# A change to a kernel

A Trainium2 kernel in Tile. Each change is traced through the code before it is run; then its result is given, and at the end why.

## The inputs

From the reference program:

~~~python
D_MODEL = 1024
BATCH = 1
SEQ = 2048
DEPTH = 1
MIX_WIDTH = D_MODEL
HEAD_DIM = 64
ATTN_WIDTH = MIX_WIDTH // 2
ATTN_HEADS = ATTN_WIDTH // HEAD_DIM
SGU_WIDTH = MIX_WIDTH - ATTN_WIDTH
SGU_GROUP_DIM = 64
SGU_GROUPS = SGU_WIDTH // SGU_GROUP_DIM
SGU_CHUNK = 128
DILATED_PATTERNS = ((128, 1), (512, 4), (2048, 16))
BLOCK_Q = 128
ROPE_THETA = 500000.0
ROT_DIM = HEAD_DIM // 4
ROT_HALF = ROT_DIM // 2
D_FF = ((8 * D_MODEL // 3 + 255) // 256) * 256
IN_PROJ_WIDTH = 3 * ATTN_WIDTH + 2 * SGU_WIDTH
RMS_EPS = 1e-6
LN_EPS = 1e-5
kernel_name = "hymba_dilated_attn_gmlp_sandwich_block"
_drawn_inputs = setup_inputs
def setup_inputs(seed: int = 0) -> dict:
    key = jax.random.key(seed)
    ks = jax.random.split(key, 20)
    f32 = jnp.float32
    def nrm(k, shape, scale):
        return jax.random.normal(k, shape, f32) * scale
    def gain(k, width):
        return 1.0 + 0.05 * jax.random.normal(k, (DEPTH, width), f32)
    x = jax.random.normal(ks[0], (BATCH, SEQ, D_MODEL), f32)
    offsets = jax.random.randint(ks[1], (BATCH, 1), 0, 4096, dtype=jnp.int32)
    positions = (jnp.arange(SEQ, dtype=jnp.int32)[None, :] + offsets).astype(jnp.int32)
    return {
        "x": x,
        "positions": positions,
        "pre_mix_norm": gain(ks[2], D_MODEL),
        "w_in": nrm(ks[3], (DEPTH, D_MODEL, IN_PROJ_WIDTH), D_MODEL ** -0.5),
        "sgu_ln_gain": gain(ks[4], SGU_WIDTH),
        "sgu_ln_bias": nrm(ks[5], (DEPTH, SGU_WIDTH), 0.02),
        "sgu_w_spatial": nrm(ks[6], (DEPTH, SGU_GROUPS, SGU_CHUNK, SGU_CHUNK), 0.5 * SGU_CHUNK ** -0.5),
        "sgu_b_spatial": 1.0 + nrm(ks[7], (DEPTH, SGU_GROUPS, SGU_CHUNK), 0.1),
        "attn_out_norm": gain(ks[8], ATTN_WIDTH),
        "sgu_out_norm": gain(ks[9], SGU_WIDTH),
        "w_out": nrm(ks[10], (DEPTH, MIX_WIDTH, D_MODEL), MIX_WIDTH ** -0.5),
        "post_mix_norm": gain(ks[11], D_MODEL),
        "pre_ffn_norm": gain(ks[12], D_MODEL),
        "w_gate": nrm(ks[13], (DEPTH, D_MODEL, D_FF), D_MODEL ** -0.5),
        "w_up": nrm(ks[14], (DEPTH, D_MODEL, D_FF), D_MODEL ** -0.5),
        "w_down": nrm(ks[15], (DEPTH, D_FF, D_MODEL), D_FF ** -0.5),
        "post_ffn_norm": gain(ks[16], D_MODEL),
    }
def setup_inputs(seed=0):
    import zlib
    import numpy as np
    out = dict(_drawn_inputs(seed))
    spreads = {}
    factors = {'sgu_ln_gain': 6.077, 'sgu_ln_bias': 32.533}
    for name, (base, spread) in spreads.items():
        noise = np.random.default_rng([zlib.crc32(name.encode()), seed]).standard_normal(out[name].shape)
        drawn = base * np.exp(spread * noise) if base else spread * noise
        out[name] = __import__('jax').numpy.asarray(drawn.astype(out[name].dtype))
    for name, factor in factors.items():
        out[name] = (out[name] * factor).astype(out[name].dtype)
    return out
~~~

## The kernel

This version passes the check below. Parts that the changes do not touch are left out, as marked.

~~~python
from contextlib import ExitStack
from itertools import islice
import numpy as np
import concourse.bass as bass
import concourse.tile as tile
from concourse import mybir
from concourse.masks import make_identity
F32 = mybir.dt.float32
F32R = mybir.dt.float32r
I32 = mybir.dt.int32
AF = mybir.ActivationFunctionType
ALU = mybir.AluOpType
PSUM = bass.MemoryType.PSUM
DRAM = bass.MemoryType.DRAM
P = 128
SEQ = 2048
DM = 1024
NM = 4
TB = 512
NH = 8
HD = 64
DFF = 2816
NFF = DFF // P
NG = NFF // 2
PROD = (1, 2, 5, 6, 3, 7, 4)
KT = DM // P
# ... lines 27 to 32 left out
    for _ in range(n):
# ... lines 34 to 39 left out
def shape_constants():
# ... lines 41 to 53 left out
    freq = np.float32(500000.0) ** (-np.arange(0, 16, 2, dtype=np.float32) / np.float32(16))
    fcol = np.repeat(freq, 16)[:, None]
    t4 = np.concatenate([m2.T, m2.T, m1.T, m0.T], axis=1)
# ... lines 57 to 62 left out
W_RAW = 3
HP_W = 1000
HP_E = 1000
HP_Q = 200
HP_O = 100
HP_P = -20
# ... lines 69 to 83 stand in the diff
F_RAW = 4
F_SUM = 6
# ... lines 86 to 96 left out
class Body:
    def __init__(self, tc, ctx, t):
        self.tc, self.nc, self.ctx, self.t = tc, tc.nc, ctx, t
        self.const = ctx.enter_context(tc.tile_pool(name="const", bufs=1))
        self.dram = ctx.enter_context(tc.tile_pool(name="scr", bufs=1, space=DRAM))
# ... lines 102 to 104 left out
        self.psv = self.early.enter_context(tc.tile_pool(name="psv", bufs=2, space=PSUM))
        self.tiny = ctx.enter_context(tc.tile_pool(name="tiny", bufs=1))
        self.wp = ctx.enter_context(tc.tile_pool(name="wp", bufs=1))
        self.wr = self.early.enter_context(tc.tile_pool(name="wr", bufs=1))
        d = self.dram
        self.kT = [[d.tile([512, TB], F32, name=f"kT{m}_{s}") for s in range(2)] for m in range(NM)]
        self.qT = [[d.tile([512, TB], F32, name=f"qT{m}_{s}") for s in range(2)] for m in range(NM)]
        self.vD = [d.tile([NH, TB, P], F32, name=f"vD{m}") for m in range(NM)]
        self.wc = [[d.tile([P, 512], F32, name=f"wc{c}_{k}") for k in range(KT)] for c in range(5)]
# ... lines 114 to 118 left out
        self.fD = [d.tile([NFF, P, TB], F32, name=f"fD{m}") for m in range(2)]
        self.fS = [[d.tile([P, TB], F32, name=f"fS{i}_{g}") for g in range(NG)] for i in range(8)]
        self.tS = [[d.tile([P, TB], F32, name=f"tS{i}_{g}") for g in range(NG)] for i in range(8)]
        self.rR = [d.tile([TB], F32, name=f"rR{m}") for m in range(NM)]
        self.aT = [d.tile([4, P, TB], F32, name=f"aT{m}") for m in range(NM)]
        self.sT = [d.tile([4, P, TB], F32, name=f"sT{m}") for m in range(NM)]
        self.x1 = [d.tile([TB, DM], F32, name=f"x1_{m}") for m in range(NM)]
        self.hD = d.tile([KT, 2, P, TB], F32, name="hD")
        self.rA = [d.tile([2 * TB], F32, name=f"rA{x}") for x in range(2)]
    def dma(self, out, in_):
        if out.dtype == F32R:
            out = out.bitcast(F32)
# ... lines 131 to 136 stand in the diff
        y = self.tiny.tile([parts, n], F32, name=name + "_y", tag="rs_y", bufs=5, padded_shape=[P, 32])
        w = self.tiny.tile([parts, n], F32, name=name + "_w", tag="rs_w", bufs=2, padded_shape=[P, 32])
# ... lines 139 to 141 left out
        for _ in range(3):
# ... lines 143 to 146 left out
    def wtile(self, src, perm=False, shape=None, save=None, pool=None, bufs=None):
        nc = self.nc
        pool, bufs = (pool, bufs) if pool else (self.wp, W_SPL)
        raw = self.wr.tile([P, 512], F32, name="w_raw", tag="w_raw", bufs=W_RAW)
        hi = pool.tile([P, 512], F32R, name="w_hi", tag="w_hi", bufs=bufs)
        lo = pool.tile([P, 512], F32R, name="w_lo", tag="w_lo", bufs=bufs)
        dst = raw if shape is None else raw.rearrange("p (a b) -> p a b", a=shape)
        self.dma(dst, src)
        if perm:
            rv = raw.rearrange("p (h a d) -> p a h d", h=8, a=8)
            hv = hi.rearrange("p (a h d) -> p a h d", h=8, a=8)
            lv = lo.rearrange("p (a h d) -> p a h d", h=8, a=8)
        else:
            rv, hv, lv = raw, hi, lo
        with self.tc.high_priority(HP_W):
# ... lines 162 to 168 stand in the diff
        hi = self.wp.tile([P, 512], F32R, name="w_hi", tag="w_hi", bufs=W_SPL)
        lo = self.wp.tile([P, 512], F32R, name="w_lo", tag="w_lo", bufs=W_SPL)
        self.dma(raw, src)
        self.dma(lo, saved)
        with self.tc.high_priority(HP_W):
            if perm:
                self.nc.scalar.copy(hi.rearrange("p (a h d) -> p a h d", h=8, a=8),
                                    raw.rearrange("p (h a d) -> p a h d", h=8, a=8))
            else:
                self.nc.scalar.copy(hi, raw)
        return hi, lo
    def group(self, nk, load, mms, evac, tail=2):
        nc = self.nc
        banks = [self.psd.tile([P, 512], F32, name="d", tag="d") for _ in range(4)]
# ... lines 183 to 192 left out
        ws = [load(k) for k in range(nk - tail, nk)]
        for b in range(4):
            for k in range(nk - tail, nk):
                emit(k, ws[k - nk + tail], b)
            with self.tc.high_priority(HP_E):
# ... lines 198 to 243 left out
        for src, dst in ((s, self.sinD), (c, self.cosD)):
            self.dma(dst.rearrange("i (g t) -> (i g) t", t=P), src)
    def spatial(self, pool):
# ... lines 247 to 253 left out
        for half in range(2):
# ... lines 255 to 258 left out
            lo = wsl[:, 4 * half:4 * half + 4, :].rearrange("p g i -> p (g i)")
            nc.scalar.copy(h, ps)
            nc.vector.tensor_tensor(lo, ps, h.bitcast(F32), ALU.subtract)
        self.wsD = self.dram.tile([P, 2, 8, P], F32, name="wsD")
        self.dma(self.wsD[:, 0], wsh)
        self.dma(self.wsD[:, 1], wsl)
    def prep(self, src, pool, tag, gcol, hi, lo, r=None, first=False):
# ... lines 266 to 288 left out
        for n in range(2):
# ... lines 290 to 293 left out
            for kt in range(4 * n, 4 * n + 4):
# ... lines 295 to 300 left out
                nc.vector.scalar_tensor_tensor(lo[kt], ps, g, hi[kt].bitcast(F32), ALU.mult, ALU.subtract)
                yield
    def stats(self, m, pool):
        nc = self.nc
        ss = self.tiny.tile([P, 2, 4], F32, name="ss", tag="ss", bufs=4)
        for n in range(2):
            for j in range(4):
                xr = pool.tile([P, 512], F32, name="xst", tag="xst", bufs=2)
                self.dma(xr, self.t["x"][0, m * TB + j * P:m * TB + (j + 1) * P, 512 * n:512 * n + 512])
                nc.scalar.activation(self.junk, xr, AF.Square, accum_out=ss[:, n, j:j + 1])
# ... lines 311 to 315 left out
    def ip_load(self, c):
        first, self.seen[c] = not self.seen[c], True
        w_in = self.t["w_in"][0].rearrange("(k p) c -> k p c", p=P)
        if not first:
            return lambda k: self.wcached(w_in[k, :, c * 512:(c + 1) * 512], self.wc[c][k], c < 2)
        return lambda k: self.wtile(w_in[k, :, c * 512:(c + 1) * 512], save=self.wc[c][k])
    def ip_load2(self, c, pool):
        self.seen[c] = True
        w_in = self.t["w_in"][0].rearrange("(k p) c -> k p c", p=P)
        kept = {}
        def load(k):
# ... lines 327 to 333 stand in the diff
        self.h[m] = [[pool.tile([P, TB], F32R, name=n, tag=n, bufs=KT) for _ in range(KT)] for n in ("hh", "hl")]
        return self.h[m]
    def ip_start(self, m, pool, first=False):
        hh, hl = self.ip_tiles(m, pool)
        yield from self.prep(self.t["x"][0, m * TB:(m + 1) * TB], self.ip, ("big", 4), 0, hh, hl, self.r0[m], first)
# ... lines 339 to 351 stand in the diff
        def mms(k, w, b):
            s = slice(b * P, (b + 1) * P)
# ... lines 354 to 361 left out
    def rotary(self, m, pool, tabs, n=1):
        rows = slice(m * TB, (m + 1) * TB)
        cs = pool.tile([P, TB], F32, name="cs", tag="cs", bufs=n)
        sn = pool.tile([P, TB], F32, name="sn", tag="sn", bufs=n)
        for half in range(2):
            for dst, src in ((cs, self.cosD), (sn, self.sinD)):
                self.dma(dst[64 * half:64 * half + 64], src[:, rows].unsqueeze(0).broadcast_to([8, 8, TB]))
        tabs[m] = cs, sn
    def ip_kq(self, m, sec, load, tabs):
        nc, pool, v = self.nc, self.ip, self.nc.vector
        scr = (self.qT, self.kT)[sec][m]
        def evac(b, ps):
            cs, sn = tabs[m]
            oh = pool.tile([P, TB], F32R, name="io", tag="io", bufs=4)
            ol = pool.tile([P, TB], F32R, name="io", tag="io", bufs=4)
            ohv, olv, src = self.s4(oh), self.s4(ol), self.i4(ps)
            if b == 0:
# ... lines 379 to 382 left out
                v.tensor_tensor(w, ps, cs, ALU.mult)
                v.tensor_tensor(w, w, u, ALU.add)
# ... lines 385 to 392 stand in the diff
        def evac(b, ps):
            pv = ps.rearrange("p (h e d) -> p h e d", h=4, e=2)
            for e in range(2):
# ... lines 396 to 402 stand in the diff
        tabs = {}
        self.rotary(m, self.ip, tabs)
# ... lines 405 to 407 left out
    def ip_su(self, m):
# ... lines 409 to 416 left out
        def evac_s(b, ps):
# ... lines 418 to 424 left out
            vh, vl = (pool.tile([P, 4, 512], F32R, name=n, tag="big", bufs=4) for n in ("vh", "vl"))
# ... lines 426 to 432 left out
        def evac_u(b, ps):
            if b == 0:
                part["ug"] = pool.tile([P, 4, 512], F32, name="ug", tag="big", bufs=4)
            nc.scalar.activation(part["ug"][:, b, :], ps, AF.Gelu)
        yield from self.group(KT, self.ip_load(3), self.tok(m), evac_u)
    def ip_gate(self, m):
# ... lines 439 to 446 stand in the diff
            ps = self.psq.tile([P, 512], F32, name="qk", tag="qk")
            for gg in range(2):
# ... lines 449 to 451 left out
                nc.tensor.matmul(o, ws[:, 0, g, :], vh[:, :, c], start=True, stop=False)
                nc.tensor.matmul(o, ws[:, 0, g, :], vl[:, :, c], start=False, stop=False)
                nc.tensor.matmul(o, ws[:, 1, g, :], vh[:, :, c], start=False, stop=True)
# ... lines 455 to 466 left out
        for _ in range(GATE_LAG):
            yield
        for ft in range(4):
            ps = self.psq.tile([P, 512], F32, name="qk", tag="qk")
            for j in range(4):
# ... lines 472 to 478 stand in the diff
        return ap.rearrange("p (r i) -> p i r", r=4)
    @staticmethod
# ... lines 481 to 486 left out
    def stacks(self, x, h):
        nc, pool = self.nc, self.ap
        nkm = 2 * (x + 1)
        def rows(scr):
            return scr.rearrange("(a h d) t -> h a d t", a=8, h=8)[h]
        qs = pool.tile([P, 4, 2, P], F32R, name="qs", tag="qs", bufs=1)
        ql = pool.tile([P, 4, 2, P], F32R, name="ql", tag="ql", bufs=1)
        ks = [pool.tile([P, TB], F32R, name="ks", tag="ks", bufs=4) for _ in range(nkm)]
        for mm in range(2):
            q = self.qT[2 * x + mm]
            for dst, src in ((qs[0:64], q[0]), (qs[64:128], q[0]), (ql[0:64], q[1]), (ql[64:128], q[1])):
                self.dma(dst[:, :, mm, :], rows(src))
        for m in range(nkm):
            for s in range(2):
                self.dma(ks[m][64 * s:64 * s + 64, :], rows(self.kT[m][s]))
        nf = 7 * x
        k1 = pool.tile([P, 8 + x, P], F32R, name="k1", tag="k1", bufs=1, padded_shape=[P, 9, P])
        for m in range(nf // 4, nkm):
            lo = max(nf, 4 * m)
            n = 4 * m + 4 - lo
            nc.gpsimd.tensor_copy(k1[:, lo - nf:lo - nf + n, :].rearrange("p j (r i) -> p j r i", r=4),
                                  ks[m].rearrange("p (r j i) -> p j r i", r=4, j=4)[:, 4 - n:4])
        return ks, k1, nf, qs, ql
    def values(self, x, h):
        pool = self.ap
        nkm = 2 * (x + 1)
        v4 = [pool.tile([P, 4, P], F32R, name="v4", tag="v4", bufs=4) for _ in range(nkm)]
        n0 = 0 if x == 0 else 7
        v1t = pool.tile([P, 8 * (x + 1) - n0, P], F32R, name="v1", tag="v1", bufs=1, padded_shape=[P, 9, P])
        v1 = {n: v1t[:, n - n0, :] for n in range(n0, 8 * (x + 1))}
        for m in range(nkm):
            self.dma(v4[m].rearrange("p r d -> p (r d)"), self.vD[m][h].rearrange("(i r) d -> i (r d)", r=4))
            lo = max(n0, 4 * m)
            cnt = 4 * m + 4 - lo
            if cnt > 0:
                src = self.vD[m][h].rearrange("(j i r) d -> r i j d", r=4, i=32)
                for r in range(4):
                    self.dma(v1t[32 * r:32 * r + 32, lo - n0:lo - n0 + cnt, :], src[r, :, 4 - cnt:4])
        return v4, v1
# ... lines 526 to 534 left out
            v.tensor_tensor(red[0:n], red[0:n], oth[0:n], op)
        return red
# ... lines 537 to 543 stand in the diff
            o = u[1][1] * 256 + u[1][2] * 128
            return a[:, o:o + u[2]]
# ... lines 546 to 567 left out
    def scores(self, x, h, st):
        nc, v, pool = self.nc, self.nc.vector, self.ap
        ks, k1, nf, qs, ql = self.stacks(x, h)
# ... lines 571 to 573 left out
        n0 = 8 * x
# ... lines 575 to 587 left out
        for n in range(max(0, n0 - 1), n0 + 8):
            kq = n - n0
            lo, hi = max(kq, 0), min(kq + 2, 8)
# ... lines 591 to 606 left out
        for us, cm in tiles:
# ... lines 608 to 610 left out
            with self.tc.high_priority(HP_Q):
                for u in us:
                    o = self.uview(u, ps, off)
                    if u[1][0] == "p":
                        n0 = u[1][1]
                        if wide(us, u):
                            o, n0 = ps[:, off:off + 256].rearrange("p (r c) -> p r c", r=4), n0 - 1
# ... lines 618 to 647 left out
    def mix(self, x, h, st, pair):
        nc, v, pool = self.nc, self.nc.vector, self.ap
        tiles, S, macc = st.pop(h)
        v4, v1 = self.values(x, h)
# ... lines 652 to 659 left out
        a1 = pool.tile([P, 1024], F32, name="a1", tag="a1", bufs=1)
        if h % 2 == 0:
            pair["at"] = pool.tile([P, 1024], F32, name="at", tag="at", bufs=1)
            pair["un"] = pool.tile([P, 1024], F32, name="un2", tag="un2", bufs=1)
            pair["rb"] = pool.tile([P, 1024], F32, name="rb", tag="rb", bufs=1)
        at, un2, rb = pair["at"], pair["un"], pair["rb"]
        seen = set()
        cnt = 0
        for phase in range(2):
            sel = [(us, s) for (us, cm), s in zip(tiles, S) if (cm is None) == (phase == 1)]
            banks = [self.psv.tile([P, 512], F32, name="pv", tag="pv") for _ in range(2)]
# ... lines 671 to 681 left out
            def pv(us, ph, pl, phase=phase, banks=banks, first=first, last=last):
                nonlocal cnt
                off = 0
                for u in us:
# ... lines 686 to 690 left out
                    else:
                        parts = []
                        for b in (0, 1):
                            lo, hi = max(u[1][1], 4 * b), min(u[1][2], 4 * b + 4)
# ... lines 695 to 707 left out
            for us, s in sel:
# ... lines 709 to 727 left out
                todo.append((us, ph, pl))
# ... lines 729 to 733 left out
            for b in range(2):
# ... lines 735 to 738 left out
                else:
# ... lines 740 to 742 left out
                    v.tensor_tensor(at[A, c].rearrange("p (i r) -> p r i", r=4),
# ... lines 744 to 748 left out
        dd = self.dram.tile([1024], F32, name=f"dd{x}_{h}")
        self.to_row(red[0:32], dd, "dn")
        self.dma(rb[A], dd.partition_broadcast(64))
        if h % 2 == 1:
            for mm in range(2):
                c = slice(512 * mm, 512 * mm + 512)
# ... lines 755 to 761 stand in the diff
                nc.scalar.activation(un2, at, AF.Square)
                v.tensor_tensor(self.ssq[x], self.ssq[x], un2, ALU.add)
        yield
    def attn_norm(self, x):
        red = self.lanes(self.ssq[x], ALU.add, "an")
# ... lines 767 to 774 stand in the diff
        nc, pool = self.nc, self.ap
# ... lines 776 to 783 stand in the diff
            for dst, src in ((qs[0:64], q[0]), (qs[64:128], q[0]), (ql[0:64], q[1]), (ql[64:128], q[1])):
                self.dma(dst[:, :, mm, :], rows(src))
# ... lines 786 to 801 stand in the diff
            cnt = 4 * m + 4 - lo
            if cnt > 0:
# ... lines 804 to 810 stand in the diff
            us = [("s", r, mm, 2 * x + mm + 1) for mm in range(2)]
            out += [us] if x == 0 else [[u] for u in us]
        for u in range(4):
            out.append([("p", 8 * x + n, max(8 * x + n - 1, 0)) for n in (2 * u, 2 * u + 1)])
        return out
    def tq_scores(self, x, ld, units, md, h2):
        nc, v, pool = self.nc, self.nc.vector, self.ap
        qs, ql, q1, ks = ld[:4]
        M, D = md
        ps = self.psq.tile([P, 512], F32, name="qk", tag="qk")
# ... lines 821 to 827 stand in the diff
                    w = n * P
                    left = [t[:, r, mm, :] for t in (qs, ql)]
                    prods = [(ps[:, off:off + w].rearrange("p (m i) -> p m i", i=P), ks[:, 0:n, r * P:(r + 1) * P])]
                    mask, c = self.tq[:, 512 - w:512], (2 * r + mm) * 4 + 2 * h2 + 1
                else:
                    _, n, k0 = u
                    left = [t[:, n - 8 * x, :] for t in q1]
                    w = (n + 1 - k0) * P
                    o = ps[:, off:off + w].rearrange("p (j r i) -> p r j i", r=4, i=32)
                    kv = ks.rearrange("p m (r j i) -> p m r j i", r=4, j=4)
# ... lines 838 to 841 left out
                    mask, c = self.tq[:, 768 - w:768], (n - 8 * x) * 4 + 2 * h2
# ... lines 843 to 845 left out
                todo.append((off, w, mask, c))
# ... lines 847 to 853 left out
    def tq_turn(self, x, units, s, ld):
        nc, v, pool = self.nc, self.nc.vector, self.ap
        v4, v1 = ld[4:]
# ... lines 857 to 860 left out
        elif units[0][0] == "s":
            _, r, mm, n = units[0]
            blocks = [(m, m) for m in range(n)]
            prods = [(v4[m][:, r, :], m * P, 128, ("s", r, mm)) for m in range(n)]
        else:
            (_, na, ka), (_, nb, kb) = units
            blocks, prods, c, src = [], [], 0, 0
            if ka < na:
                blocks.append((0, 0))
                prods.append((v1[ka], 0, 128, ("p", na, 1)))
                c, src = 1, 1
            blocks += [(src, ("m", c, 0)), (src + 1, ("m", c, 1)), (src + 2, c + 2)]
            prods += [(v1[na], c * P, 256, ("p", na, 2)), (v1[nb], (c + 2) * P, 128, ("p", nb, 1))]
        w = len(blocks) * P
        tp = self.psq.tile([P, 512], F32, name="qk", tag="qk")
        with self.tc.high_priority(HP_T):
            for src, dst in blocks:
                i = s[:, src * P:(src + 1) * P]
                if isinstance(dst, int):
                    nc.tensor.transpose(tp[:, dst * P:(dst + 1) * P], i, self.ident)
                else:
                    o = tp[:, dst[1] * P:dst[1] * P + 256].rearrange("p (r n i) -> p r n i", r=4, n=2)
                    nc.tensor.transpose(o[:, :, dst[2], :], i.rearrange("p (r i) -> p r i", r=4), self.ident)
# ... lines 884 to 888 left out
    def tq_heads(self, x):
# ... lines 890 to 892 left out
        ns = sum(b[0][0] == "s" for b in banks)
        loads, weights, stat, outs = {}, {}, {}, {}
        def a_step(i):
            h, b = divmod(i, nb)
# ... lines 897 to 905 stand in the diff
            if h % 2 == 0:
                outs[h // 2] = [pool.tile([P, 4, 2, P], F32, name=n, tag=n, bufs=1) for n in ("a1", "un")]
            return outs[h // 2]
        def pv(i, todo, acc):
            h, b = divmod(i, nb)
            prods, ph, pl = todo
            near = b >= ns
            lst = acc.setdefault((h, near), [self.psv.tile([P, 512], F32, name="pv", tag="pv") for _ in range(2)])
            for vv, c, w, (kind, at, n) in prods:
                if kind == "s":
                    k, lo = at // 2, (at % 2) * 256 + n * P if w == 128 else (at % 2) * 256
                    o = lst[k][:, lo:lo + w]
                    mine = [o, ph[:, c:c + w], pl[:, c:c + w]]
                else:
                    q = at - 8 * x
# ... lines 921 to 927 left out
                with self.tc.high_priority(HP_P):
                    nc.tensor.matmul(mine[0], vv, mine[1], start=first, stop=False, skip_group_check=True)
                    nc.tensor.matmul(mine[0], vv, mine[2], start=False, stop=left[key] == 0, skip_group_check=True)
            if b in (ns - 1, nb - 1):
                A, B = (slice(0, 64), slice(64, 128)) if h % 2 == 0 else (slice(64, 128), slice(0, 64))
                dst = tiles(h)[int(near)] if not near else outs[h // 2][1]
# ... lines 934 to 953 left out
        for i in range(n):
# ... lines 955 to 963 left out
            if i >= PV_LAG and (i - PV_LAG) % (2 * nb) == 2 * nb - 1:
                wait.append([T_END, self.tq_merge(x, (i - PV_LAG) // (2 * nb), stat, outs)])
# ... lines 966 to 974 left out
        drain(self.tq_merge(x, NH // 2 - 1, stat, outs))
# ... lines 976 to 981 left out
    def tq_merge(self, x, pr, stat, outs):
        nc, v, pool = self.nc, self.nc.vector, self.ap
        M, D = stat.pop(pr)
        a1, un = outs.pop(pr)
        T = pool.tile([P, 2, 32], F32, name="tqT", tag="tqT", bufs=1)
# ... lines 987 to 999 stand in the diff
        E = pool.tile([32, 2, 2, 32], F32, name="tqE", tag="tqE", bufs=1)
        v.tensor_tensor(mn, C[:, 0, :, 0:32], C[:, 1, :, 0:32], ALU.min)
        for t in range(2):
            v.tensor_tensor(W[:, t], mn, C[:, t, :, 0:32], ALU.subtract)
        nc.scalar.activation(W, W, AF.Exp)
        for t in range(2):
            v.tensor_tensor(E[:, t], W[:, t], C[:, t, :, 32:64], ALU.mult)
        v.tensor_tensor(mn, E[:, 0], E[:, 1], ALU.add)
        v.reciprocal(mn, mn)
        for t in range(2):
# ... lines 1010 to 1021 stand in the diff
        for half in range(2):
            z = slice(2 * half, 2 * half + 2)
            v.tensor_tensor(a1[:, z], a1[:, z], wb[0][:, z], ALU.mult)
            v.tensor_tensor(un[:, z], un[:, z], wb[1][:, z], ALU.mult)
# ... lines 1026 to 1032 stand in the diff
            sq = a1.rearrange("p r m i -> p (r m i)")
            nc.scalar.activation(sq, at, AF.Square)
            v.tensor_tensor(self.ssq[x], self.ssq[x], sq, ALU.add)
        yield
    def ff_pools(self, pool, apool, ypool, xr):
        self.fp, self.fa, self.yp, self.xr = pool, apool, ypool, xr
    def out_rows(self, m, n_k, load, ops, res, gain, dst, keep):
        nc, v, pool = self.nc, self.nc.vector, self.fp
        y = [self.yp.tile([P, 4, 512], F32, name="y", tag="y", bufs=2) for _ in range(2)]
        ss = self.tiny.tile([P, 2, 4], F32, name="ssy", tag="ssy", bufs=3)
        grow = []
        for n in range(2):
            g = pool.tile([P, 512], F32, name="grow", tag="grow", bufs=1)
            self.dma(g, self.t[gain][0, 512 * n:512 * n + 512].partition_broadcast(P))
            grow.append(g)
        if keep:
# ... lines 1049 to 1055 stand in the diff
                xs[i] = self.xr[0].tile([P, 512], F32, name="xr", tag=self.xr[1], bufs=self.xr[2])
                self.dma(xs[i], res[j * P:(j + 1) * P, 512 * n:512 * n + 512])
        def row(i, r):
# ... lines 1059 to 1065 stand in the diff
        for n in range(2):
            def evac(b, ps, n=n):
# ... lines 1068 to 1070 left out
        for i in range(ahead):
# ... lines 1072 to 1084 left out
        yield
    def out_proj(self, m):
# ... lines 1087 to 1097 stand in the diff
                    self.dma(raw, self.aT[m][kt])
                    v.tensor_tensor(raw, raw, rb, ALU.mult)
                    g = self.gT[:, 8 + kt:9 + kt]
                    nc.scalar.activation(ah[kt], raw, AF.Copy, scale=g)
                    v.scalar_tensor_tensor(al[kt], raw, g, ah[kt].bitcast(F32), ALU.mult, ALU.subtract)
                else:
                    self.dma(raw, self.sT[m][kt - 4])
                    nc.scalar.copy(ah[kt], raw)
                    v.tensor_tensor(al[kt], raw, ah[kt].bitcast(F32), ALU.subtract)
# ... lines 1107 to 1114 left out
    def ffn_prep(self, m):
        pool = self.fp
        ah = [self.fa.tile([P, TB], F32R, name="ah", tag="ah", bufs=KT) for _ in range(KT)]
        al = [self.fa.tile([P, TB], F32R, name="al", tag="al", bufs=KT) for _ in range(KT)]
        self.act = ah, al
        yield from self.prep(self.x1[m], self.fa, ("xs", 1), 16, ah, al, self.r1[m])
    def ffn_up(self, m):
# ... lines 1122 to 1126 left out
        for g in range(NFF // 2):
            cols = slice(256 * g, 256 * g + 256)
            def load(k):
                ks = slice(2 * k, 2 * k + 2)
                return (self.wtile(wg[:, ks, cols], shape=2), self.wtile(wu[:, ks, cols], shape=2))
# ... lines 1132 to 1137 left out
                    out += [(wh[:, s], ah[kt]), (wh[:, s], al[kt]), (wl[:, s], ah[kt])]
                return out
# ... lines 1140 to 1153 stand in the diff
        fh[ff] = pool.tile([P, TB], F32R, name="fh", tag="fh", bufs=nb)
        fl[ff] = pool.tile([P, TB], F32R, name="fl", tag="fl", bufs=nb)
        self.nc.scalar.copy(fh[ff], s)
        self.nc.vector.tensor_tensor(fl[ff], s, fh[ff].bitcast(F32), ALU.subtract)
    def ffn_down(self, m):
        t, pool = self.t, self.fp
# ... lines 1160 to 1166 stand in the diff
        def ops(k, w, b):
            s = slice(b * P, (b + 1) * P)
# ... lines 1169 to 1171 left out
    def split(self, src):
        nc = self.nc
        hi = self.wp.tile([P, 512], F32R, name="w_hi", tag="w_hi", bufs=W_SPL)
        lo = self.wp.tile([P, 512], F32R, name="w_lo", tag="w_lo", bufs=W_SPL)
        hv, lv = hi, lo
        if len(src.shape) == 3:
            hv, lv = (t.rearrange("p (a b) -> p a b", a=src.shape[1]) for t in (hi, lo))
        with self.tc.high_priority(HP_W):
            nc.scalar.copy(hv, src)
            nc.vector.tensor_tensor(lv, src, hv.bitcast(F32), ALU.subtract)
        return hi, lo
    def gain_b(self, i, ps, slot, b=None):
        nc, v, q = self.nc, self.nc.vector, self.nc.gpsimd
        A, B, D, E = (slot(n) for n in range(4))
        with self.tc.high_priority(HP_E):
# ... lines 1187 to 1200 left out
    def st_raw(self, g, n, pool):
        w = self.t[("w_gate", "w_up")[n]][0].rearrange("(k p) c -> p k c", p=P)
        r = []
        for j in range(2):
            r.append((pool.tile([P, 1024], F32, name="raw", tag="raw", bufs=F_RAW) if n == 0 else
# ... lines 1206 to 1210 left out
    def st_prep(self, pool):
# ... lines 1212 to 1215 left out
        def keep(i, kt, src):
            hi = self.hp.tile([P, TB], F32R, name="th", tag="th", bufs=28)
            lo = self.hp.tile([P, TB], F32R, name="tl", tag="tl", bufs=28)
# ... lines 1219 to 1221 left out
        rr = [pool.tile([P, TB], F32, name="rr", tag="rr", bufs=2) for _ in range(2)]
# ... lines 1223 to 1253 left out
    def st_up(self, pool, spool):
        nc, t, v, q = self.nc, self.t, self.nc.vector, self.nc.gpsimd
        for g in range(NG):
# ... lines 1257 to 1259 left out
            for n in range(2):
# ... lines 1261 to 1270 left out
                for i in PROD:
                    hi, lo = self.split(left[i])
# ... lines 1273 to 1301 left out
    def st_down(self, pool):
        nc, t, v, q = self.nc, self.t, self.nc.vector, self.nc.gpsimd
        wd = t["w_down"][0].rearrange("(k p) c -> k p c", p=P)
        slots = [pool.tile([P, 4, 512], F32, name="sl", tag="sl", bufs=4) for _ in range(4)]
# ... lines 1306 to 1311 left out
            r = self.rw.tile([P, 2, 512], F32, name="raw", tag="raw", bufs=F_RAW)
# ... lines 1313 to 1317 left out
        def rows(blk, js, r):
            dst = t["out"][0, (2 + blk) * TB:(3 + blk) * TB]
            for j in js:
                for n in range(2):
                    xr = pool.tile([P, 512], F32, name="xr", tag="xr", bufs=4)
                    self.dma(xr, self.x1[2 + blk][j * P:(j + 1) * P, 512 * n:512 * n + 512])
                    yj = slots[[s for s in ends if ends[s] == (blk, n)][0]][:, j, :]
# ... lines 1325 to 1344 left out
        for i in PROD:
            banks = [self.psf.tile([P, 512], F32, name="d", tag="d", bufs=6) for _ in range(4)]
            def mm(b, k, w):
# ... lines 1348 to 1384 left out
        for _ in g:
# ... lines 1386 to 1392 left out
def merge(a, na, b, nb):
    drain(_merge(a, na, b, nb))
def build(tc, t):
    with ExitStack() as ctx:
# ... lines 1397 to 1399 left out
        ip = ipx.enter_context(tc.tile_pool(name="ip", bufs=1, side="left"))
        b.ip = ip
        with tc.tile_pool(name="sp", bufs=1, side="right") as sp:
            with tc.tile_pool(name="su", bufs=1) as su:
# ... lines 1404 to 1414 left out
            with tc.tile_pool(name="su2", bufs=1) as su:
# ... lines 1416 to 1420 left out
        def attn(x, setup):
            atx = ExitStack()
            at = atx.enter_context(tc.tile_pool(name="at", bufs=1, side="right"))
            setup(at)
            b.ssq = [at.tile([P, 1024], F32, name="ssq")] * 2
            return atx
        def tq_heads(x):
            yield from b.tq_heads(x)
            yield from b.attn_norm(x)
        def heads(x):
            st, pair = {}, {}
            yield from b.scores(x, 0, st)
            for h in range(NH):
                ahead = b.scores(x, h + 1, st) if h + 1 < NH else iter(())
                for step in b.mix(x, h, st, pair):
                    yield
                    if step:
                        next(ahead, None)
                        yield
# ... lines 1440 to 1453 stand in the diff
        ipx.close()
# ... lines 1455 to 1473 stand in the diff
            sp = b.st_prep(pp)
            merge(d1, 49 - ST_AT, chain(islice(sp, 20), call(b.st_first), sp), 29)
# ... lines 1476 to 1478 left out
        with tc.tile_pool(name="up", bufs=1, side="left") as up:
            with tc.tile_pool(name="us", bufs=1, side="right") as us:
                drain(b.st_up(up, us))
        with tc.tile_pool(name="dn", bufs=1, side="left") as dn:
# ... lines 1483 to 1486 left out
def kernel(**inputs):
# ... lines 1488 to 1491 left out
    for name in _INS:
        a = np.ascontiguousarray(inputs[name])
        arrays[f"in_{name}"] = a
        args[name] = nc.dram_tensor(f"in_{name}", a.shape, mybir.dt.from_np(a.dtype), kind="ExternalInput").ap()
# ... lines 1496 to 1503 left out
~~~

## The check

Each version is built for the chip and then run in the instruction-level simulator with its race detector on. The run must end, and the outputs must be finite and agree with the reference within bounds. A version can fail by a data race, a semaphore race, a deadlock, NaN or inf, wrong values, a read of memory that it has not written, or a refusal by the build. The simulator fills memory that was never written with NaN and refuses most reads of bytes that still belong to an earlier tile. Tile gives a tile its slot at its first write; tiles of one tag take their slots in the order in which the code first writes them, while other ready work may be reordered; a deadlock over slots is found when the kernel is built.

## Change 1, to the kernel above

~~~diff
--- before.py
+++ after.py
@@ -69,15 +69,16 @@
 WARM = 24
 W_KEPT = 10
 SU_AT = 1
-XR = 1
+T_BUF = 5
 T_LAG = 2
 T_END = 3
-HP_T = 0
+HP_T = 200
+HP_S = 0
 BIG = 3.0e38
 PV_LAG = 1
 GATE_LAG = 1
 PV_BUF = 3
-R1 = 1.2
+R0 = 1.25
 R2 = 1.1
 W_SPL = 4
 ST_AT = 10
@@ -131,6 +132,12 @@
         if in_.dtype == F32R:
             in_ = in_.bitcast(F32)
         self.nc.sync.dma_start(out, in_)
+    def put(self, out, in_):
+        if out.dtype == F32R:
+            out = out.bitcast(F32)
+        if in_.dtype == F32R:
+            in_ = in_.bitcast(F32)
+        self.nc.gpsimd.dma_start(out, in_)
     def rstd(self, ss, n, inv_n, eps, name, parts=P):
         v = self.nc.vector
         a = self.tiny.tile([parts, n], F32, name=name + "_a", tag="rs_a", bufs=2, padded_shape=[P, 32])
@@ -162,7 +169,7 @@
             nc.scalar.copy(hv, rv)
             nc.vector.tensor_tensor(lv, rv, hv.bitcast(F32), ALU.subtract)
         if save is not None:
-            self.dma(save, lo)
+            self.put(save, lo)
         return hi, lo
     def wcached(self, src, saved, perm):
         raw = self.wr.tile([P, 512], F32, name="w_raw", tag="w_raw", bufs=W_RAW)
@@ -327,7 +334,7 @@
             kept[k] = self.wtile(w_in[k, :, c * 512:(c + 1) * 512], perm=c < 2, pool=pool, bufs=W_KEPT)
             return kept[k]
         def again(k):
-            self.dma(self.wc[c][k], kept[k][1])
+            self.put(self.wc[c][k], kept[k][1])
             return kept.pop(k)
         return load, again
     def ip_tiles(self, m, pool):
@@ -339,13 +346,13 @@
     def ip_keep(self, m):
         for k in range(KT):
             for i in range(2):
-                self.dma(self.hD[k, i], self.h[m][i][k])
+                self.put(self.hD[k, i], self.h[m][i][k])
                 yield
     def ip_again(self, m):
         h = self.ip_tiles(m, self.ip)
         for k in range(KT):
             for i in range(2):
-                self.dma(h[i][k], self.hD[k, i])
+                self.put(h[i][k], self.hD[k, i])
             yield
     def tok(self, m):
         hh, hl = self.h[m]
@@ -385,8 +392,8 @@
                 src = self.i4(w)
             nc.scalar.copy(ohv, src)
             v.tensor_tensor(olv, src, ohv.bitcast(F32), ALU.subtract)
-            self.dma(scr[0][b * P:(b + 1) * P, :], oh)
-            self.dma(scr[1][b * P:(b + 1) * P, :], ol)
+            self.put(scr[0][b * P:(b + 1) * P, :], oh)
+            self.put(scr[1][b * P:(b + 1) * P, :], ol)
         yield from self.group(KT, load, self.feat(m), evac)
     def ip_v(self, m, load):
         nc, pool, v = self.nc, self.ip, self.nc.vector
@@ -396,7 +403,7 @@
                 vo = pool.tile([P, 4, 2, HD], F32R, name="io", tag="io", bufs=4)
                 nc.scalar.copy(vo[:, :, e, :], pv[:, :, e, :])
                 v.tensor_tensor(vo[:, :, 1 - e, :], pv[:, :, e, :], vo[:, :, e, :].bitcast(F32), ALU.subtract)
-                self.dma(self.vD[m][e::2, b * P:(b + 1) * P, :].rearrange("h p d -> p h d"),
+                self.put(self.vD[m][e::2, b * P:(b + 1) * P, :].rearrange("h p d -> p h d"),
                          vo.rearrange("p h s d -> p h (s d)"))
         yield from self.group(KT, load, self.tok(m), evac)
     def ip_qkv(self, m):
@@ -439,8 +446,7 @@
         nc, pool, v = self.nc, self.ip, self.nc.vector
         part = self.su.pop(m)
         vh, vl, ug = part["vh"], part["vl"], part["ug"]
-        ws = pool.tile([P, 2, 8, P], F32R, name="ws", tag="big", bufs=4)
-        self.dma(ws, self.wsD)
+        ws = self.ws
         for _ in range(GATE_LAG):
             yield
         for g2 in range(4):
@@ -472,7 +478,7 @@
                 nc.tensor.transpose(ps[:, j * P:(j + 1) * P], ug[:, j, ft * P:(ft + 1) * P], self.ident)
             o = pool.tile([P, TB], F32, name="io", tag="io", bufs=4)
             nc.scalar.activation(o, ps, AF.Copy, scale=self.gT[:, 12 + ft:13 + ft])
-            self.dma(self.sT[m][ft], o)
+            self.put(self.sT[m][ft], o)
             yield
     @staticmethod
     def s4(ap):
@@ -537,7 +543,7 @@
     def to_row(self, src, dst, name):
         t = self.tiny.tile([32, 32], F32, name=name + "_w", tag="ln_w", bufs=2)
         self.nc.vector.transpose(t, src)
-        self.dma(dst.rearrange("(b a) -> b a", a=32), t)
+        self.put(dst.rearrange("(b a) -> b a", a=32), t)
     @staticmethod
     def qview(u, a):
         if u[1][0] == "s":
@@ -755,7 +761,7 @@
                 v.tensor_tensor(at[:, c], at[:, c], un2[:, c], ALU.add)
                 t3 = at[:, c].rearrange("p (i r) -> p r i", r=4)
                 v.tensor_tensor(t3, t3, rb.rearrange("p (r m i) -> p r m i", r=4, m=2)[:, :, mm, :], ALU.mult)
-                self.dma(self.aT[2 * x + mm][h // 2], at[:, c])
+                self.put(self.aT[2 * x + mm][h // 2], at[:, c])
             if h == 1:
                 nc.scalar.activation(self.ssq[x], at, AF.Square)
             else:
@@ -767,8 +773,11 @@
         r = self.rstd(red[0:32], 32, 1.0 / 512, RMS_EPS, "an", parts=32)
         self.to_row(r, self.rA[x], "an")
         yield
-    def tq_pools(self, pool):
+    def tq_pools(self, x, pool):
         self.ap, self.lt = pool, "at"
+        if x == 0:
+            self.ws = pool.tile([P, 2, 8, P], F32R, name="wgt")
+            self.dma(self.ws, self.wsD)
         self.tq = pool.tile([P, C_END - C_T4], F32, name="cstq")
         self.dma(self.tq, self.t["consts"][:, C_T4:C_END])
     def tq_load(self, x, h):
@@ -776,8 +785,8 @@
         nkm = 2 * (x + 1)
         def rows(scr):
             return scr.rearrange("(a h d) t -> h a d t", a=8, h=8)[h]
-        qs = pool.tile([P, 4, 2, P], F32R, name="qs", tag="qs", bufs=2)
-        ql = pool.tile([P, 4, 2, P], F32R, name="ql", tag="ql", bufs=2)
+        qs = pool.tile([P, 4, 2, P], F32R, name="qs", tag="qs", bufs=1)
+        ql = pool.tile([P, 4, 2, P], F32R, name="ql", tag="ql", bufs=1)
         ks = pool.tile([P, nkm, TB], F32R, name="ks", tag="ks", bufs=2)
         for mm in range(2):
             q = self.qT[2 * x + mm]
@@ -786,16 +795,20 @@
         for m in range(nkm):
             for s in range(2):
                 self.dma(ks[64 * s:64 * s + 64, m, :], rows(self.kT[m][s]))
-        q1 = []
-        for src in (qs, ql):
+        return [qs, ql, None, ks, None, None]
+    def tq_near(self, x, h, ld):
+        nc, pool = self.nc, self.ap
+        nkm = 2 * (x + 1)
+        ld[2] = []
+        for src in ld[:2]:
             d = pool.tile([P, 8, P], F32R, name="q1", tag="q1", bufs=2)
             for mm in range(2):
                 nc.gpsimd.tensor_copy(d[:, 4 * mm:4 * mm + 4, :].rearrange("p j (r i) -> p j r i", r=4),
                                       src[:, :, mm, :].rearrange("p r (j i) -> p j r i", j=4))
-            q1.append(d)
-        v4 = [pool.tile([P, 4, P], F32R, name="v4", tag="v4", bufs=2 * nkm) for _ in range(nkm)]
+            ld[2].append(d)
+        v4 = [pool.tile([P, 4, P], F32R, name="v4", tag="v4", bufs=4) for _ in range(nkm)]
         n0 = 0 if x == 0 else 7
-        v1t = pool.tile([P, 8 * (x + 1) - n0, P], F32R, name="v1", tag="v1", bufs=2)
+        v1t = pool.tile([P, 8 * (x + 1) - n0, P], F32R, name="v1", tag="v1", bufs=2 - x)
         for m in range(nkm):
             self.dma(v4[m].rearrange("p r d -> p (r d)"), self.vD[m][h].rearrange("(i r) d -> i (r d)", r=4))
             lo = max(n0, 4 * m)
@@ -804,7 +817,7 @@
                 src = self.vD[m][h].rearrange("(j i r) d -> r i j d", r=4, i=32)
                 for r in range(4):
                     self.dma(v1t[32 * r:32 * r + 32, lo - n0:lo - n0 + cnt, :], src[r, :, 4 - cnt:4])
-        return qs, ql, q1, ks, v4, {n: v1t[:, n - n0, :] for n in range(n0, 8 * (x + 1))}
+        ld[4:] = v4, {n: v1t[:, n - n0, :] for n in range(n0, 8 * (x + 1))}
     def tq_banks(self, x):
         out = []
         for r in range(4):
@@ -821,7 +834,7 @@
         s = pool.tile([P, 512], F32, name="S", tag="S", bufs=T_LAG + 4)
         off = 0
         todo = []
-        with self.tc.high_priority(HP_Q):
+        with self.tc.high_priority(HP_S):
             for u in units:
                 if u[0] == "s":
                     _, r, mm, n = u
@@ -897,9 +910,10 @@
             if b == 0:
                 if h == 0:
                     loads[0] = self.tq_load(x, 0)
+                self.tq_near(x, h, loads[h])
                 if h % 2 == 0:
                     stat[h // 2] = [pool.tile([P, 32], F32, name=n, tag=n, bufs=2) for n in ("tqM", "tqD")]
-            if b == 1 and h + 1 < NH:
+            if b == ns + 1 and h + 1 < NH:
                 loads[h + 1] = self.tq_load(x, h + 1)
             weights[i] = self.tq_scores(x, loads[h], banks[b], stat[h // 2], h % 2)
         def tiles(h):
@@ -987,13 +1001,13 @@
         v.transpose(T[:, 0, :], M)
         v.transpose(T[:, 1, :], D)
         rr = self.dram.tile([P, 64], F32, name=f"rr{x}_{pr}")
-        self.dma(rr, T.rearrange("p s i -> p (s i)"))
+        self.put(rr, T.rearrange("p s i -> p (s i)"))
         C = pool.tile([32, 2, 2, 64], F32, name="tqC", tag="tqC", bufs=1)
         rv = rr.rearrange("(q h t) e -> t q h e", h=2, t=2)
-        self.dma(C[:, 1], rv[1])
+        self.put(C[:, 1], rv[1])
         rn = rr.rearrange("(q a h t) e -> t a q h e", a=4, h=2, t=2)
         for a in range(4):
-            self.dma(C[8 * a:8 * a + 8, 0], rn[0, a])
+            self.put(C[8 * a:8 * a + 8, 0], rn[0, a])
         yield
         mn = pool.tile([32, 2, 32], F32, name="tqm", tag="tqm", bufs=1)
         W = pool.tile([32, 2, 2, 32], F32, name="tqW", tag="tqW", bufs=1)
@@ -1010,12 +1024,12 @@
             v.tensor_tensor(W[:, t], W[:, t], mn, ALU.mult)
         ww = self.dram.tile([2, 2, 1024], F32, name=f"ww{x}_{pr}")
         for a in range(4):
-            self.dma(ww.rearrange("t h (q a i) -> a q (t h) i", a=4, i=32)[a],
+            self.put(ww.rearrange("t h (q a i) -> a q (t h) i", a=4, i=32)[a],
                      W[8 * a:8 * a + 8].rearrange("q t h i -> q (t h) i"))
         wb = [pool.tile([P, 4, 2, P], F32, name=n, tag=n, bufs=1) for n in ("ws", "wn")]
         for t in range(2):
             for h2 in range(2):
-                self.dma(wb[1 - t][64 * h2:64 * h2 + 64].rearrange("p r m i -> p (r m i)"),
+                self.put(wb[1 - t][64 * h2:64 * h2 + 64].rearrange("p r m i -> p (r m i)"),
                          ww[t, h2].partition_broadcast(64))
         yield
         at = pool.tile([P, 1024], F32, name="at", tag="at", bufs=1)
@@ -1026,7 +1040,7 @@
         for mm in range(2):
             c = slice(512 * mm, 512 * mm + 512)
             v.tensor_tensor(at[:, c].rearrange("p (i r) -> p r i", r=4), un[:, :, mm, :], a1[:, :, mm, :], ALU.add)
-            self.dma(self.aT[2 * x + mm][pr], at[:, c])
+            self.put(self.aT[2 * x + mm][pr], at[:, c])
         if pr == 0:
             nc.scalar.activation(self.ssq[x], at, AF.Square)
         else:
@@ -1049,7 +1063,7 @@
             sk = self.tiny.tile([P, 2, 4], F32, name="ssk", tag="ssk", bufs=3)
         xs = {}
         todo = [(n, j) for n in range(2) for j in range(4)]
-        ahead = self.xr[2]
+        ahead = self.xr[3]
         def fetch(i):
             if i < 8:
                 n, j = todo[i]
@@ -1059,7 +1073,7 @@
             n, j = todo[i]
             yj = y[n][:, j, :]
             v.scalar_tensor_tensor(yj, yj, r, xs[i], ALU.mult, ALU.add)
-            self.dma(dst[j * P:(j + 1) * P, 512 * n:512 * n + 512], yj)
+            self.put(dst[j * P:(j + 1) * P, 512 * n:512 * n + 512], yj)
             if keep:
                 nc.scalar.activation(self.junk, yj, AF.Square, accum_out=sk[:, n, j:j + 1])
             fetch(i + ahead)
@@ -1087,11 +1101,11 @@
         nc, t, v, pool = self.nc, self.t, self.nc.vector, self.fp
         ah = [self.fa.tile([P, TB], F32R, name="ah", tag="ah", bufs=KT) for _ in range(KT)]
         al = [self.fa.tile([P, TB], F32R, name="al", tag="al", bufs=KT) for _ in range(KT)]
-        rb = pool.tile([P, TB], F32, name="rbw", tag="tmp", bufs=4)
+        rb = pool.tile([P, TB], F32, name="rbw", tag="tmp", bufs=T_BUF)
         order = [4, 5, 6, 7, 0, 1, 2, 3]
         with self.tc.high_priority(HP_O):
             for kt in order:
-                raw = pool.tile([P, TB], F32, name="araw", tag="tmp", bufs=4)
+                raw = pool.tile([P, TB], F32, name="araw", tag="tmp", bufs=T_BUF)
                 if kt < 4:
                     if kt == 0:
                         self.dma(rb, self.rA[m // 2][(m % 2) * TB:(m % 2 + 1) * TB].partition_broadcast(P))
@@ -1140,14 +1154,14 @@
             hold = {}
             def evac(b, ps, g=g, hold=hold):
                 if b < 2:
-                    s = pool.tile([P, TB], F32, name="sil", tag="tmp", bufs=4)
+                    s = pool.tile([P, TB], F32, name="sil", tag="tmp", bufs=T_BUF)
                     nc.scalar.activation(s, ps, AF.Silu)
                     hold[b] = s
                 else:
                     s = hold[b - 2]
                     v.tensor_tensor(s, ps, s, ALU.mult)
                     ff = 2 * g + b % 2
-                    self.dma(self.fD[m][ff], s)
+                    self.put(self.fD[m][ff], s)
             yield from self.group(KT // 2, load, feat, evac, tail=1)
     def fsplit(self, ff, s, pool, nb):
         fh, fl = self.f
@@ -1160,7 +1174,7 @@
         wd = t["w_down"][0].rearrange("(k p) c -> k p c", p=P)
         fh, fl = self.f
         def load_d(k, n):
-            s = pool.tile([P, TB], F32, name="araw", tag="tmp", bufs=4)
+            s = pool.tile([P, TB], F32, name="araw", tag="tmp", bufs=T_BUF)
             self.dma(s, self.fD[m][k])
             self.fsplit(k, s, pool, 2)
             return self.wtile(wd[k, :, 512 * n:512 * n + 512]) + (fh[k], fl[k])
@@ -1440,14 +1454,14 @@
                 for _ in ahead:
                     yield
             yield from b.attn_norm(x)
-        atx = attn(0, b.tq_pools)
+        atx = attn(0, lambda pool: b.tq_pools(0, pool))
         G = 8 + 2 * GATE_LAG
         g0 = b.ip_gate(0)
         w1 = chain(b.ip_su(1), b.ip_again(0), _merge(b.ip_su(0), 10, b.ip_gate(1), G), islice(g0, GATE_LAG + 4),
                    _merge(b.ip_start(2, ip), 16, g0, GATE_LAG + 4), b.ip_su(2),
                    _merge(b.ip_qkv(2), 30, b.ip_gate(2), 2 * G), b.ip_start(3, ip), b.ip_su(3),
                    _merge(b.ip_qkv(3), 30, b.ip_gate(3), 2 * G))
-        merge(w1, 4 * 50 + 24 + 4 * G, tq_heads(0), 133 * R1)
+        merge(w1, 4 * 50 + 24 + 4 * G, tq_heads(0), 133 * R0)
         atx.close()
         atx = attn(1, b.attn_pools)
         b.sbufs = 12
@@ -1455,19 +1469,19 @@
         ffx, fax = ExitStack(), ExitStack()
         ff = ffx.enter_context(tc.tile_pool(name="ff", bufs=1, side="left"))
         fa = fax.enter_context(tc.tile_pool(name="fa", bufs=1, side="left"))
-        b.ff_pools(ff, fa, ff, (ff, "xr", 1))
+        b.ff_pools(ff, fa, ff, (ff, "tmp", T_BUF, 3))
         merge(chain(b.out_proj(0), b.out_proj(1), b.ffn_prep(0), b.ffn_up(0),
                     _merge(b.ffn_down(0), 49, b.ffn_prep(1), 12), b.ffn_up(1)), 269, heads(1), (8 * 29 + 1) * R2)
         atx.close()
         with tc.tile_pool(name="ob", bufs=1, side="right") as ob:
-            b.ff_pools(ff, fa, ff, (ob, "xr", 8))
+            b.ff_pools(ff, fa, ff, (ob, "xr", 8, 8))
             drain(b.out_proj(2))
-            b.ff_pools(ff, ob, ob, (ob, "xr", 8))
+            b.ff_pools(ff, ob, ob, (ob, "xr", 8, 8))
             drain(b.out_proj(3))
         fax.close()
         b.hp = ctx.enter_context(tc.tile_pool(name="hp", bufs=1, side="right"))
         b.rw = ctx.enter_context(tc.tile_pool(name="rw", bufs=1, side="right"))
-        b.ff_pools(ff, None, ff, (ff, "tmp", 4))
+        b.ff_pools(ff, None, ff, (ff, "tmp", T_BUF, T_BUF - 1))
         with tc.tile_pool(name="pp", bufs=1, side="right") as pp:
             d1 = b.ffn_down(1)
             drain(islice(d1, ST_AT))
~~~

### Trace

1. Hunks in order.
 - Constants: `XR` goes and `T_BUF = 5` arrives. `HP_T` goes from 0 to 200, `HP_S = 0` is new, and `R1` becomes `R0 = 1.25`.
 - `put`: a DMA issued from GpSimd, with the same bitcasts as `dma`.
 - `wtile`, `ip_load2`, `ip_keep`, `ip_again`, the `ip_kq`/`ip_v` evacuations, the `sT`, `to_row`, `aT`, `tq_merge`, `out_rows` and `fD` transfers: `dma` becomes `put`.
 - `ip_gate`: the per-call `ws` tile (tag "big") is replaced by `self.ws`.
 - `tq_pools(x, pool)`: allocates and loads `self.ws` ("wgt") when x is 0.
 - `tq_load`: `qs`/`ql` go from 2 bufs to 1, and it returns a list with three empty places.
 - `tq_near`: fills `q1`, `v4`, `v1`. The `v4` bufs go from `2 * nkm` to 4, and `v1` from 2 to `2 - x`.
 - `tq_scores`: priority `HP_S`.
 - `a_step`: calls `tq_near` at b == 0, and the next `tq_load` moves from b == 1 to b == ns + 1.
 - `out_rows`: `ahead = self.xr[3]`. "tmp" becomes 5 bufs, and the `xr` tuples gain a fourth entry.

2. New names. `self.xr[3]` is read in `out_rows`, and all four printed `ff_pools` calls now pass a 4-tuple: `(ff, "tmp", T_BUF, 3)`, `(ob, "xr", 8, 8)` twice, `(ff, "tmp", T_BUF, T_BUF - 1)`. `tq_pools` gained an argument, and its printed caller is `lambda pool: b.tq_pools(0, pool)`, matching `setup(at)`. `R0` is used in the merge that used `R1`. Whether an unprinted line still names `R1` or `XR` cannot be seen.

3. Are the `put` operands legal on the GpSimd queue? The Trainium skill's DMA page ties transposes to HWDGE and casts to SWDGE. These are plain copies, and F32R is bitcast to F32 on both sides, so nothing casts. No operand is in PSUM: `oh`, `vo`, `o`, `T`, `W`, `at`, `yj` are SBUF tiles and the other sides are DRAM. The widest scatter printed is `vD[m][e::2, ...]`: 4 heads x 128 rows of 512 B, or 512 runs. `wb` reads a 4 KiB row into 64 partitions. Neither is a long list of element-sized runs, and every access pattern is the one `dma` carried.

4. Does a write on one queue and a read on another lose order? In `tq_merge`, `self.put(rr, ...)` is followed by `self.put(C[:, 1], rv[1])`; in `out_rows`, `put` writes `x1`, which `prep` reads with `self.dma`. The same skill page warns that no queue orders such a pair; only the completion semaphore does. Tile builds those waits from the access history of each tile, and `rr`, `ww`, `x1`, `hD`, `wc`, `fD`, `aT` and `rA` are all tiles of the DRAM pool. The dependence is on the bytes, not the issuing queue. Closed by `self.dram.tile(...)` at each allocation.

5. Can GpSimd's single stream block itself, now that it holds both puts and the `q1` copies? A put of `oh` waits for the Vector/Scalar split; a `q1` copy waits for `qs` on the sync queue. Tile places instructions in one dependency-respecting order, so a wait on that stream refers to something already placed. It may slow the kernel, but it makes no cycle.

6. Who writes `self.ws` before its first read? `atx = attn(0, ...)` runs `setup(at)`, which does `self.dma(self.ws, self.wsD)`. `g0 = b.ip_gate(0)` only creates a generator, and its body runs inside the following `merge`. The printed gates 0, 1, 2 and 3 all sit in `w1`, merged before `atx.close()`. `wsD` is filled by `spatial` through `self.dma(self.wsD[:, 0], wsh)`; its call lies in an unprinted region, and the old gate read needed the same earlier write. The shape [P, 2, 8, P] matches `ws[:, 1, g, :]`. The name "wgt" differs from tag "ws" in `tq_merge`, so it does not share that one-buffer slot.

7. Tag "big", 4 slots. Before, each gate added `ws` beside `vh`, `vl`, `ug`. In `_merge(b.ip_su(0), 10, b.ip_gate(1), G)`, slots hold vh1, vl1, ug1, and vh0 can now take the fourth. vl0 waits for vh1 or vl1, which gate 1 releases after its spatial matmuls. Those matmuls read vh1, vl1 and `self.ws` and write "qk" banks, and none needs vl0. Removing a claimant leaves no new wait.

8. `qs` with one slot, x = 0. `tq_banks(0)` gives 4 banks "s" and 4 banks "p", so ns = 4 and nb = 8.
 - h = 0, b = 0: `tq_load(x, 0)`, then `tq_near` copies `qs`, `ql` into `q1`. Scores for b = 0..3 read `t[:, r, mm, :] for t in (qs, ql)`.
 - b = 4: scores read `q1` and `ks`.
 - b = 5: `loads[1] = self.tq_load(x, 1)` claims the only `qs` slot. Remaining scores b = 5, 6, 7 use `left = [t[:, n - 8 * x, :] for t in q1]`, never `qs`.
 Every reader of head 0's `qs` precedes the claim in code order. Head 7 loads nothing, by `h + 1 < NH`. `ks` has 2 slots: at b = 5 of h, the tile of h-1 has had its last score at i = 8h - 1. No cycle here.

9. `q1`: 2 slots and two tiles per head. At b = 0 of h = 1 (i = 8), both slots wait for head 0's scores, the last of them at i = 7, already emitted. `v4`: 2 tiles per head in 4 slots, the same number as `2 * nkm` with nkm = 2. `v1`: 2 slots at x = 0. At i = 8 the pending turns and products lag by `T_LAG = 2` and `PV_LAG = 1`, so head 0's values may still be read while head 1 takes the other half. At i = 16, head 0's readers are long emitted. Closed by the two-head capacity.

10. List handling. `ld` starts with 6 places. `ld[2] = []` then two appends fill `q1`. `ld[4:] = v4, {...}` replaces two places by two. `qs, ql, q1, ks = ld[:4]` and `v4, v1 = ld[4:]` then unpack correctly. `tq_near` comes before `weights[i] = self.tq_scores(...)` in the same step, so `q1` is not None. Only `tq_heads(0)` is printed as used; head set 1 goes through `heads(1)` and `attn_pools`.

11. Could "tmp" with 5 slots starve? During the `heads(1)` merge, `out_rows` holds 3 `xr` tiles ahead. Even if they were fetched before the products, 2 slots remain: `out_proj` needs `rb` plus one `raw`, exactly 2, and `load_d` needs 1. In the last stage ahead is 4, leaving 1 for `araw`, which is released after `fsplit`. In code order `row(i)` reads `xs[i]` and only then fetches i + ahead, so in that order at most ahead + 1 are live: 4, then 5. `sil` holds two via `hold`. With ("xr", 8, 8), all 8 fit and `if i < 8` stops further fetches. No starvation.

12. Space. At x = 0, `self.ws` adds 2 x 8 x 128 x 4 = 8192 B. `qs` and `ql` each drop one buffer of 4 x 2 x 128 x 4 = 4096 B, so 8192 B go. In `ff`, "tmp" adds 2048 B and the one-buffer "xr" of 2048 B leaves. Both sums are zero.

13. Priorities. `HP_T` 200 moves transposes forward and `HP_S` 0 moves scores back, while both claim tag "qk" in code order. A transpose depends on its own S tile from an earlier score, so raised priority cannot place it before that. S has `T_LAG + 4` = 6 slots, unchanged. `R0` only changes the interleaving ratio of two streams that share pools by tag.

14. Weighing. The riskiest new access is the one-slot `qs` reload at b = ns + 1. It is closed by `left = [t[:, n - 8 * x, :] for t in q1]`, since banks after ns never read `qs`. Next is the shared "tmp" tag, closed by the count in step 11. What remains is unprinted lines and the merge ratio. The forecast is a pass.

Verdict before the run: it passes the check (chance of passing: 84 in 100).

### Result

The version passed the check. It also gave the right result on a Trainium2 chip.

## Why change 1 passed

A near version deadlocked:

~~~text
DeadlockException: Deadlock detected!
Tile cs_4264 (needed by I-4266, InstDMACopy from kernel.py::133) is waiting for a slot of tag 'cs' (without tag= or offset=, a tile's tag is its name) of pool 'ip' (bufs=1); all of that tag's slots are held by lng_3696.
Tile sn_4265 (needed by I-4267, InstDMACopy from kernel.py::133) is waiting for a slot of tag 'sn' (without tag= or offset=, a tile's tag is its name) of pool 'ip' (bufs=1); all of that tag's slots are held by lnb_3697.
Tile ws_3368 (needed by I-3372, InstDMACopy from kernel.py::139) is waiting for a slot of tag 'ws' (without tag= or offset=, a tile's tag is its name) of pool 'at' (bufs=1); all of that tag's slots are held by ws_1751.
[cut]
~~~

From that version to this one:

~~~diff
--- before.py
+++ after.py
@@ -73,5 +73,6 @@
 T_LAG = 2
 T_END = 3
-HP_T = 0
+HP_T = 200
+HP_S = 0
 BIG = 3.0e38
 PV_LAG = 1
@@ -776,5 +777,5 @@
         self.ap, self.lt = pool, "at"
         if x == 0:
-            self.ws = pool.tile([P, 2, 8, P], F32R, name="ws")
+            self.ws = pool.tile([P, 2, 8, P], F32R, name="wgt")
             self.dma(self.ws, self.wsD)
         self.tq = pool.tile([P, C_END - C_T4], F32, name="cstq")
@@ -834,5 +835,5 @@
         off = 0
         todo = []
-        with self.tc.high_priority(HP_Q):
+        with self.tc.high_priority(HP_S):
             for u in units:
                 if u[0] == "s":
~~~

The change moves the gate's weight tile into the attention pool of x = 0: `self.ws = pool.tile([P, 2, 8, P], F32R, name="wgt")`. It is written once in `tq_pools`, and `ip_gate` reads it through `ws = self.ws` until the last gate in `w1`. `tq_merge` allocates from the same pool (`self.ap`) tiles with `tag=n, bufs=1 ... for n in ("ws", "wn")`. A tile without `tag=` or `offset=` takes its name as its tag, as the message says. The name "wgt" therefore keeps the long-lived tile out of the one-slot tag 'ws'.

The near version used `name="ws"`. Its message shows `ws_3368`, needed by a copy issued from `put`, waiting in pool 'at' with bufs=1 while `ws_1751` holds the slot. The holder is `self.ws`: it cannot be released before its last gate read, and `tq_merge` asks for the slot while gates are still to come in the merged streams. The waits of `cs` and `sn` on `lng_3696` and `lnb_3697` are likely further links of that cycle; the cut message and left-out lines do not show how.

The priority edits also differ, but neither gives tag 'ws' a second slot. The rename alone is not run. The `qs` reload at `b == ns + 1` is safe because later banks read `q1`.

The trace in hindsight. The forecast was right. Step 6 decided it: "The name "wgt" differs from tag "ws" in `tq_merge`, so it does not share that one-buffer slot." Step 14 then ranked the `qs` reload as riskiest and left this name out.

Taken in code order, no step's count is false. Step 5's "makes no cycle" is right for this version, but it rests on a general guess about placed instructions. It does not weigh slot waits, and the near version's blocked copy is a `put` waiting for a slot. Steps 2 and 6 left open unprinted uses of `R1` or `XR` and the unprinted call of `spatial`; the pass settles that none of them breaks the build or the run.

To carry over. When a tile is moved into another pool and kept alive across a merged stream, compare its name, which without `offset=` is its default tag, with every tag of that pool.
